# A change to a kernel

A Trainium2 kernel in Tile. Each change is traced through the code before it is run; then its result is given, and at the end why.

## The inputs

From the reference program:

~~~python
D_MODEL = 1024
BATCH = 1
SEQ = 1024
DEPTH = 1
A_HEADS = 8
A_HEAD_DIM = 64
A_WIDTH = A_HEADS * A_HEAD_DIM
IDX_HEADS = 8
IDX_DIM = 32
INDEX_TOPK = 256
SPARSE_Q_BLOCK = 64
N_BUCKETS = 32
MAX_DISTANCE = 128
B_HEADS = 4
B_KEY_DIM = 64
B_VAL_DIM = 128
B_KEY_WIDTH = B_HEADS * B_KEY_DIM
B_WIDTH = B_HEADS * B_VAL_DIM
GATE_RANK = 16
GATE_TEMP = 16.0
GLA_CHUNK = 64
MIX_WIDTH = A_WIDTH + B_WIDTH
PROJ_SPLITS = (A_WIDTH, A_WIDTH, A_WIDTH,
               IDX_HEADS * IDX_DIM, IDX_DIM, IDX_HEADS,
               B_KEY_WIDTH, B_KEY_WIDTH, B_WIDTH,
               GATE_RANK, B_WIDTH)
PROJ_WIDTH = 3 * A_WIDTH + IDX_HEADS * IDX_DIM + IDX_DIM + IDX_HEADS + 2 * B_KEY_WIDTH + B_WIDTH + GATE_RANK + B_WIDTH
N_GROUPS = 4
EXPERTS_PER_GROUP = 8
N_EXPERTS = N_GROUPS * EXPERTS_PER_GROUP
EXPERT_TOPK = 2
D_EXPERT = 256
EPS = 1e-6
kernel_name = "hymba_dsa_gla_hier_moe_layer"
_drawn_inputs = setup_inputs
def setup_inputs(seed: int = 0) -> dict:
    key = jax.random.key(seed)
    ks = jax.random.split(key, 20)
    f32 = jnp.float32
    nrm = lambda k, shape, scale: jax.random.normal(k, shape, f32) * scale
    return {
        "x": nrm(ks[0], (BATCH, SEQ, D_MODEL), 1.0),
        "norm1_g": 1.0 + nrm(ks[1], (DEPTH, D_MODEL), 0.01),
        "w_in": nrm(ks[2], (DEPTH, D_MODEL, PROJ_WIDTH), D_MODEL ** -0.5),
        "q_norm_g": 1.0 + nrm(ks[3], (DEPTH, A_HEAD_DIM), 0.01),
        "k_norm_g": 1.0 + nrm(ks[4], (DEPTH, A_HEAD_DIM), 0.01),
        "rel_bias": nrm(ks[5], (N_BUCKETS, A_HEADS), 0.5),
        "gla_gate_w2": nrm(ks[6], (DEPTH, GATE_RANK, B_KEY_WIDTH), GATE_RANK ** -0.5),
        "gla_gate_b": nrm(ks[7], (DEPTH, B_KEY_WIDTH), 0.1),
        "gla_out_norm_g": 1.0 + nrm(ks[8], (DEPTH, B_VAL_DIM), 0.01),
        "w_out": nrm(ks[9], (DEPTH, MIX_WIDTH, D_MODEL), MIX_WIDTH ** -0.5),
        "norm2_g": 1.0 + nrm(ks[10], (DEPTH, D_MODEL), 0.01),
        "w_router_group": nrm(ks[11], (DEPTH, D_MODEL, N_GROUPS), D_MODEL ** -0.5),
        "b_router_group": nrm(ks[12], (DEPTH, N_GROUPS), 0.01),
        "w_router_expert": nrm(ks[13], (DEPTH, D_MODEL, N_EXPERTS), D_MODEL ** -0.5),
        "b_router_expert": nrm(ks[14], (DEPTH, N_EXPERTS), 0.01),
        "w_exp_gate": nrm(ks[15], (DEPTH, N_EXPERTS, D_MODEL, D_EXPERT), D_MODEL ** -0.5),
        "w_exp_up": nrm(ks[16], (DEPTH, N_EXPERTS, D_MODEL, D_EXPERT), D_MODEL ** -0.5),
        "w_exp_down": nrm(ks[17], (DEPTH, N_EXPERTS, D_EXPERT, D_MODEL), D_EXPERT ** -0.5),
    }
def setup_inputs(seed=0):
    import zlib
    import numpy as np
    out = dict(_drawn_inputs(seed))
    spreads = {}
    factors = {'norm1_g': 2.768,
     'q_norm_g': 8.0,
     'k_norm_g': 8.0,
     'gla_out_norm_g': 4.208,
     'norm2_g': 3.089,
     'b_router_group': 4.868,
     'b_router_expert': 4.497}
    for name, (base, spread) in spreads.items():
        noise = np.random.default_rng([zlib.crc32(name.encode()), seed]).standard_normal(out[name].shape)
        drawn = base * np.exp(spread * noise) if base else spread * noise
        out[name] = __import__('jax').numpy.asarray(drawn.astype(out[name].dtype))
    for name, factor in factors.items():
        out[name] = (out[name] * factor).astype(out[name].dtype)
    return out
~~~

## The kernel

This version passes the check below. Parts that the changes do not touch are left out, as marked.

~~~python
from contextlib import ExitStack
from statistics import NormalDist
import numpy as np
import concourse.bass as bass
import concourse.tile as tile
from concourse import mybir
from concourse._compat import with_exitstack
F32 = mybir.dt.float32
F32R = mybir.dt.float32r
F16 = mybir.dt.float16
BF = mybir.dt.bfloat16
I32 = mybir.dt.int32
U8 = mybir.dt.uint8
AF = mybir.ActivationFunctionType
OP = mybir.AluOpType
AX = mybir.AxisListType
PSUM = bass.MemoryType.PSUM
DRAM = bass.MemoryType.DRAM
P = 128
S = 1024
D = 1024
NT = S // P
KC = D // P
EPS = 1e-6
QA, KA, VA, IQ, GLR, QB, KB, VB, RG = 0, 512, 1024, 1536, 2856, 1832, 2088, 2344, 2872
TOPK = 256
TARGET = 252.0
NSEARCH = 7
NROUND = 5
MASKE = ('GV', 'GV', 'GV', 'GV', 'GV', 'GV', 'GV', 'VV')
NEG = -1e30
MARK = -3e38
OUTSIDE = -2e38
MARK_T = -2.5e38
CAP = 96
NE = 32
WBUFS = 9
XBUFS = 2
MT = 1
H2 = 2
STEPS = (4, 9, 24, 46, 47)
SPLIT0 = 'GVGGGGGV'
HOLD = (0, 0, 1, 1, 2, 2, 2, 3)
AHEAD = (1, 4)
SLT = 4
RING = (4, 2)
LAG = 2
LAST = [(1, 29), (1, 30), (0, 31), (1, 31)]
DEEP = 4
MULT = ('VVVGGVVV', 'VVVVVVVV')
BY_VR = ('GVVVGVGV', 'GGVGGGGG')
BY_QKV = ('GGGGGGGG', 'GGGGGGGG')
THEN = ((0, 1), (-1,), (2,), ())
HELD = (12, 2, 3, 1)
FIRST = 2
AFTER = (3, 3, 4, 4, 4, 5, 5, 5, 6, 6, 7, 7)
GATE = (2, 2)
YLAST = 2
UNITS_U = 'VVVGVVVV'
UNITS_D = ' V V'
DELAY = 34
QK2 = 2
QKS = 1
QKE = 'VVGV'
SPLITO = 'GGGVGVGG'
OUTLAST = 6
RF = (0.8, 130)
SPLIT_AT = (0, 0, 0, 0, 0, 0, 0, 1)
OPAT = (0, 3)
SHARE = (None, (1, 1, 1, 1, 1, 1, 0.85, 1.3), (1, 1, 1, 1, 1, 1, 0.85, 1.3), (1, 1, 1, 1, 1, 1, 1, 1.3))
ROOM = (2.2, 2.8, 3.15, 3.3)
OROOM = (0, 0, 0, 6000, 6000, 6000, 6000, 6000, 0)
LOG_FLOOR = -21.0 * 16.0
LEVELS = (64, 32, 16, 8)
BUCKET_START = [0, 1, 2, 3, 4, 5, 6, 7, 8, 9, 10, 11, 12, 13, 14, 15, 16, 19, 21, 24, 27, 31, 35, 40, 46, 52, 59,
                67, 77, 87, 99, 113]
CF_ZQ = 0
CF_CS = CF_ZQ + 6
CF_TOK = CF_CS + 6
CF_IOTA8 = CF_TOK + NT
CF_FILL = CF_IOTA8 + 8
CF_STEP = CF_FILL + NT
CF_IDENT = CF_STEP + 4
CF_EPS = CF_IDENT + P
CF_N = CF_EPS + 2
CH_TRI = 0
CH_ONE = P
CH_IOTA = 2 * P
CH_N = CH_IOTA + NE
# ... lines 90 to 121 left out
def layer(ctx, tc, x, norm1_g, w_in, q_norm_g, k_norm_g, rel_bias, gla_gate_w2, gla_gate_b, gla_out_norm_g, w_out,
# ... lines 123 to 125 left out
    V, A, G, T = nc.vector, nc.scalar, nc.gpsimd, nc.tensor
    def f32(ap):
        return ap.bitcast(F32)
    A.preload_act_table_set("natural_log_exp_and_others")
    const = ctx.enter_context(tc.tile_pool(name="const", bufs=1, side="left"))
    p_psum = ExitStack()
    psum = p_psum.enter_context(tc.tile_pool(name="psum", bufs=2, space=PSUM))
    n_mm, n_tp = 3, 2
    dram = ctx.enter_context(tc.tile_pool(name="dram", bufs=1, space=DRAM))
    def ps_pj():
        return psum.tile([P, 512], F32, tag="pj", name="pj", bufs=2)
    def ps_tp():
        return psum.tile([P, 4, P], F32, tag="tp", name="tp", bufs=n_tp)
    def ps_mm():
        return psum.tile([P, 512], F32, tag="mm", name="mm", bufs=n_mm)
    def ps_po():
        return psum.tile([P, 512], F32, tag="po", name="po", bufs=1)
    def rsqrt(pool, y, ss, scale, bias, n, eng=None):
        e = eng or V
        u = pool.tile([P, n], F32, name="rs_u", tag=f"rs_u{n}")
        w = pool.tile([P, n], F32, name="rs_w", tag=f"rs_w{n}")
        A.activation(w, ss, AF.Ln, scale=scale, bias=eps[bias])
        A.activation(w, w, AF.Exp, scale=-0.5)
# ... lines 149 to 163 left out
    cf = const.tile([P, CF_N], F32, name="cf")
    nc.sync.dma_start(cf, con[:, :CF_N])
    ident = cf[:, CF_IDENT:CF_IDENT + P]
    eps = {EPS: cf[:, CF_EPS:CF_EPS + 1], 64 * EPS: cf[:, CF_EPS + 1:CF_EPS + 2]}
    ch = const.tile([P, CH_N], F16, name="ch")
    g1 = const.tile([P, KC], F32, name="g1")
    gs = const.tile([P, 5], F32, name="gs")
    gvo, gb, gqk, gk_ = gs[:, 0:1], gs[:, 1:3], gs[:, 3:4], gs[:, 4:5]
    rb = const.tile([32, 8], F32, name="rb")
    rstd = const.tile([P, NT], F32, name="rstd")
    nrstd = const.tile([P, NT], F32, name="nrstd")
    ssq = const.tile([P, NT], F32, name="ssq")
    h2d = dram.tile([S, D + NE], F32, name="h2d")
    skrow = dram.tile([8, 384], F32, name="skrow")
    skew = dram.tile([P, 8, 384], F32, name="skew")
    mixd = [dram.tile([P, KC, P], F32, name=f"mixd{t}") for t in range(NT)]
    rtp = ctx.enter_context(tc.tile_pool(name="rtp", bufs=1, side="left"))
    sel = rtp.tile([P, NT, NE], F16, name="sel")
    gates_k = rtp.tile([P, NT, NE], F32, name="gates_k")
    p_hold = ExitStack()
    hold = [p_hold.enter_context(tc.tile_pool(name=f"hold{i}", bufs=HOLD.count(i) * (i % 2 + 1), side="left"))
            for i in range(4)]
    def two_parts(t):
        pool = hold[HOLD[t]]
        if HOLD[t] % 2:
            return [pool.tile([P, D], F32R, name="w4", tag="w4") for _ in range(2)]
        w = pool.tile([P, 2, D], F32R, name="w8", tag="w8")
        return [w[:, 0], w[:, 1]]
    p_mask = ExitStack()
    mkp = p_mask.enter_context(tc.tile_pool(name="mkp", bufs=1, side="left"))
    gm = mkp.tile([P, 5, P], U8, name="gm")
    w2 = mkp.tile([16, 256], F32, name="w2")
    glr = mkp.tile([P, NT, 16], F32, name="glr")
    maskb = mkp.tile([P, NT * (NT + 1) // 2 * P], BF, name="maskb")
    def mask(t, a=0, b=None):
        o = t * (t + 1) // 2 * P
        return maskb[:, o + a:o + ((t + 1) * P if b is None else b)]
    p_h = ExitStack()
    wp = p_h.enter_context(tc.tile_pool(name="wp", bufs=WBUFS, side="right"))
    hT = []
    p2 = ExitStack()
    gqp = p2.enter_context(tc.tile_pool(name="gqp", bufs=10, side="right"))
    p1 = ExitStack()
    scp = p1.enter_context(tc.tile_pool(name="scp", bufs=1, side="left"))
    acc = {t: scp.tile([P, (t + 1) * P], F32, name=f"acc{t}") for t in range(2, NT)}
    p1b = ExitStack()
    idp = p1b.enter_context(tc.tile_pool(name="idp", bufs=2, side="left"))
    p1c = ExitStack()
    w1p = p1c.enter_context(tc.tile_pool(name="w1p", bufs=1, side="right"))
    def load_w(pieces, pool=None, width=384, by="GGGGGGGG"):
        wh, wl = [], []
        for kk in range(0, KC, 2):
            raw = wp.tile([P, 2, 384], F32, tag="wr", name="wr", bufs=3)[:, :, :width]
# ... lines 217 to 221 left out
            for k in range(2):
                a = (pool or wp).tile([P, width], F32R, tag=f"wh{kk + k}" if pool else "wh", name="wh")
                b = (pool or wp).tile([P, width], F32R, tag=f"wl{kk + k}" if pool else "wl", name="wl")
# ... lines 225 to 229 left out
    def project_steps(t, w, done, width=384):
        wh, wl = w
        ps = ps_pj()
        for k in range(KC):
            hh, hl = hT[t][0][:, k], hT[t][1][:, k]
            for i, (x_, y_) in enumerate(((hh, wh), (hh, wl), (hl, wh))):
                T.matmul(ps[:, :width], x_, y_[k], start=(k == 0 and i == 0), stop=(k == KC - 1 and i == 2))
                if k == KC - 1 and i == 2:
                    done(ps)
                yield width * 0.43
    def project(t, w, width=384):
        out_ = []
        for _ in project_steps(t, w, out_.append, width):
            pass
        return out_[0]
    def prepare(t):
        xt = idp.tile([P, D], F32, name="xt", tag="big", bufs=3)
        nc.sync.dma_start(xt, x[0, t * P:(t + 1) * P])
        hT.append([w.rearrange("p (k t) -> p k t", k=KC) for w in two_parts(t)])
        sq = idp.tile([P, D], BF, name="sq", tag="sq", bufs=1)
        for hf in range(2):
# ... lines 251 to 254 left out
            xs = idp.tile([P, 4, P], F32, name="xs", tag="xs")
# ... lines 256 to 259 left out
        A.activation(sq, xt, AF.Square, accum_out=ssq[:, c])
# ... lines 261 to 275 left out
    k4T = idp.tile([P, S], F32R, name="k4T", bufs=1)
    iww = idp.tile([P, NT, 8], F32, name="iww", bufs=1)
    q4Ts = {}
    prs = {}
    def index_evac(t, pj):
        pr = prs[t] = idp.tile([P, 312], F32, name="pr", tag="pr")
        A.activation(pr, pj[:, :312], AF.Copy, scale=rstd[:, t:t + 1])
        V.tensor_scalar(iww[:, t], pr[:, 288:296], 0.0625, None, op0=OP.mult)
    def index_operands(t):
        pr = prs[t]
        k4 = idp.tile([P, 2, 2, 32], F32R, name="k4", tag="k4")
# ... lines 287 to 295 left out
        q4 = idp.tile([P, 8, 2, 2, 32], F32R, name="q4", tag="q4", bufs=1)
# ... lines 297 to 301 left out
        q4T = idp.tile([P, 8, P], F32R, name="q4T", tag="q4T", bufs=3)
# ... lines 303 to 309 left out
    st = {n: scp.tile([P, 6], F32, name="st_" + n) for n in ("mean", "sd")}
    def score_sums(t):
        m = t * P
        j = slice(t - 2, t - 1)
        A.activation(mask(t, 0, m), acc[t][:, :m], AF.Copy, accum_out=st["mean"][:, j])
        G.tensor_scalar(st["mean"][:, j], st["mean"][:, j], 1.0 / m, None, op0=OP.mult)
        G.tensor_copy(mask(t, m), acc[t][:, m:])
        jk = idp.tile([P, D], BF, name="sq", tag="sq", bufs=1)
        A.activation(jk[:, :m], acc[t][:, :m], AF.Square, scale=m ** -0.5, accum_out=st["sd"][:, j])
    def score_steps(t):
        q4T = q4Ts[t]
        L = (t + 1) * P
        for h in range(8):
            rl = idp.tile([P, S], F32, name="rl", tag="big", bufs=3)
# ... lines 324 to 336 left out
    def qkv_load(p):
        c = p * P
        return load_w([(QB + c, P), (KB + c, P), (VB + 2 * c, P)], by=BY_QKV[p])
    def vr_load(p):
        c = p * P
        return load_w([(VB + 2 * c + P, P), (RG + 2 * c, 2 * P)], by=BY_VR[p])
    def evac_qkv(p, t, pj):
        gq[p, t] = gqp.tile([P, 384], F32, name="gq", tag="gq", bufs=9)
        A.activation(gq[p, t], pj[:, :384], AF.Copy, scale=rstd[:, t:t + 1])
    def evac_vr(p, t, pj):
        g = pools["gvp"].tile([P, 384], F32, name="gv", tag="gv", bufs=NT)
        gv[p, t] = g
        A.activation(g[:, :P], pj[:, :P], AF.Copy, scale=rstd[:, t:t + 1])
        e = g[:, P:]
        A.activation(e, pj[:, P:384], AF.Exp, scale=nrstd[:, t:t + 1])
        A.activation(e, e, AF.Ln, bias=1.0)
        A.activation(e, e, AF.Exp, scale=-1.0)
        V.scalar_tensor_tensor(e, pj[:, P:384], rstd[:, t:t + 1], e, op0=OP.mult, op1=OP.mult)
    def project_qkv(p, t, w):
        evac_qkv(p, t, project(t, w))
    def project_vr(p, t, w):
        evac_vr(p, t, project(t, w))
    for t in range(2, NT):
        prepare(t)
    craw = idp.tile([P, CH_N + 5 * P], F32, name="craw", tag="big", bufs=3)
# ... lines 362 to 367 left out
    def relative_bias():
        ps = ps_pj()
        T.matmul(ps[:8, :384], rb, bkt, start=True, stop=True)
        A.activation(sk, ps[:8, :384], AF.Copy, scale=-1.0)
        nc.sync.dma_start(skrow, sk)
        nc.sync.dma_start(skew, skrow[None].to_broadcast([P, 8, 384]))
    def filler():
# ... lines 375 to 381 left out
        pools["gvp"] = p2.enter_context(tc.tile_pool(name="gvp", bufs=1, side="right"))
# ... lines 383 to 415 left out
    glp = p2.enter_context(tc.tile_pool(name="glp", bufs=1, side="right"))
    srp = p1.enter_context(tc.tile_pool(name="srp", bufs=2, side="left"))
    st.update({n: srp.tile([P, 6], F32, name="st_" + n, bufs=1) for n in
               "v c lo hi clo chi num den w tmp".split()})
    gei = srp.tile([P, 6], I32, name="gei", bufs=1)
    lti = srp.tile([P, 6], I32, name="lti", bufs=1)
# ... lines 422 to 433 left out
    def search(it):
        for t in range(2, NT):
            j = t - 2
            jk = srp.tile([P, S], BF, name="jb", tag="jb")
# ... lines 438 to 467 left out
    nbad = const.tile([P, 1], F32, name="nbad")
    def search_end():
# ... lines 470 to 475 left out
        zero = srp.tile([P, P], F32, name="zero", tag="zero", bufs=1)
# ... lines 477 to 483 left out
    def make_mask(t):
        j = t - 2
        L = (t + 1) * P
        m8 = srp.tile([P, 8], F32, name="m8", tag="m8")
        k8 = srp.tile([P, 8], F32, name="k8", tag="k8")
        kp = srp.tile([P, 8], I32, name="kp", tag="kp")
        b1 = srp.tile([P, S], F32, name="b1", tag="jk")
# ... lines 491 to 497 left out
        b2 = srp.tile([P, S], F32, name="b2", tag="jk")
        V.match_replace(b2[:, :L], k8, b1[:, :L], MARK)
        V.tensor_scalar(mask(t), b2[:, :L], MARK_T, -NEG, op0=OP.is_gt, op1=OP.mult)
    st_s = [glp.tile([P, P], F32, name=f"st_s{p}") for p in range(2)]
    at = [glp.tile([P, 2, 2, P], F32, name=f"at{i}") for i in range(1)]
    for a in at:
        G.memset(a, 0.0)
    def halves(ap, h):
        v = ap.rearrange("p a t -> p (a t)").rearrange("p (n s) -> p n s", s=2 * h)
        return v[:, :, :h], v[:, :, h:]
    def by_head():
        return [ps_mm()[:, :2 * P].rearrange("p (i t) -> p i t", i=2) for _ in range(2)]
    stage, gla_out = {}, {}
    def run(g):
        for _ in g:
            pass
    def weave(main, fill):
        room = 0
        for ns in main:
            room += ns
            while room > 0:
                ns = next(fill, None)
                if ns is None:
                    room = 0
                    break
                room -= ns
    def gla1(p, u):
        ts = (2 * u, 2 * u + 1)
        tp = ps_tp()
        for i, t in enumerate(ts):
            T.transpose(tp[:, i], gq[p, t][:, 0:P], ident)
            T.transpose(tp[:, 2 + i], gq[p, t][:, P:2 * P], ident)
        qk = glp.tile([P, 4, P], F32, name="qk", tag="qk", bufs=2)
        A.activation(qk, tp, AF.Copy)
        qT, kTt = qk[:, 0:2], qk[:, 2:4]
        zp = ps_tp()
        for i, t in enumerate(ts):
            T.transpose(zp[:16, 2 + i], glr[:, t], ident)
        glT = glp.tile([16, 2, P], F32, name="glT", tag="glT")
        A.activation(glT, zp[:16, 2:4], AF.Copy)
        yield 700
        T.matmul(zp[:, 0:2].rearrange("p a t -> p (a t)"), w2[:, p * P:(p + 1) * P],
                 glT.rearrange("p a t -> p (a t)"), start=True, stop=True)
        zb = glp.tile([P, 2, P], F32, name="zb", tag="zb")
        l = glp.tile([P, 2, P], F32, name="l", tag="l")
        A.activation(zb, zp[:, 0:2], AF.Identity, bias=gb[:, p:p + 1])
        A.activation(l, zb, AF.Abs)
        A.activation(l, l, AF.Exp, scale=-1.0)
        A.activation(l, l, AF.Ln, bias=1.0)
# ... lines 547 to 549 left out
        b = glp.tile([P, 2, P], F32, name="b", tag="b")
        bc = glp.tile([P, 2, P], F32, name="bc", tag="bc")
# ... lines 552 to 554 left out
        dd = glp.tile([P, 6, 2, P], F32, name="dd", tag="dd", bufs=2)
        for i, h in enumerate(LEVELS):
            b0, b1 = halves(b, h)
            d0, d1 = halves(dd[:, i], h)
# ... lines 559 to 565 left out
        en = glp.tile([P, 2, P], F32, name="en", tag="en", bufs=2)
        A.activation(en, dd[:, 5], AF.Exp, scale=-0.0625)
        A.activation(dd, dd, AF.Exp, scale=0.0625)
        eb = glp.tile([P, 2, P], F32, name="eb", tag="eb", bufs=2)
        A.activation(eb, b, AF.Exp, scale=0.0625)
        el = glp.tile([P, 2], F32, name="el", tag="el", bufs=2)
        V.tensor_copy(el, eb[:, :, P - 1])
        on = [G if c == "G" else V for c in MULT[p]]
        for i, h in enumerate(LEVELS):
            e0, e1 = halves(dd[:, i], h)
            on[i].tensor_tensor(e0, halves(kTt, h)[0], e0, op=OP.mult)
            on[i].tensor_tensor(e1, halves(qT, h)[1], e1, op=OP.mult)
        kd, qd, qc, kc = dd[:, 4], eb, dd[:, 5], en
        on[4].tensor_tensor(kd, kTt, kd, op=OP.mult)
        on[5].tensor_tensor(qd, qT, qd, op=OP.mult)
        on[6].tensor_tensor(qc, qT, qc, op=OP.mult)
        on[7].tensor_tensor(kc, kTt, kc, op=OP.mult)
        stage[p, u] = dd, qd, qc, kc, kd, el
        yield 100
    def gla2(p, u):
        ts = (2 * u, 2 * u + 1)
        dd, qd, qc, kc, kd, el = stage.pop((p, u))
        a = at[0]
        rows = (slice(0, 64), slice(64, 128))
        for lv in range(5):
            pav = by_head()
            for i in range(2):
                for h in range(2):
                    if lv < 4:
                        n = LEVELS[lv]
                        T.matmul(pav[h][:, i, :64].rearrange("p (n s) -> p n s", s=n), dd[rows[h], lv, i],
                                 dd[rows[h], lv, i].rearrange("p (n s) -> p n s", s=2 * n)[:, :, n:],
                                 start=True, stop=True)
                    else:
                        T.matmul(pav[h][:, i], kc[rows[h], i], qc[rows[h], i], start=True, stop=True)
            for h in range(2):
                if lv < 4:
                    m = 64 // n
                    V.copy_predicated(
                        a[:, h].rearrange("p i (n s) -> p i n s", s=2 * n)[:, :, :, n:],
                        gm[:, lv].rearrange("p (n s) -> p n s", s=2 * n)[:, None, :, n:].to_broadcast([P, 2, m, n]),
                        pav[h][:, :, :64].rearrange("p i (n s) -> p i n s", s=n))
                else:
                    V.copy_predicated(a[:, h], gm[:, lv, None, :].to_broadcast([P, 2, P]), pav[h])
            yield 500
            if lv == 1 and p in gla_out:
                gla_out.pop(p)()
        tk = ps_tp()
        for i in range(2):
            T.transpose(tk[:, i], kd[:, i], ident)
        kt = glp.tile([P, 2, P], F32, name="kt", tag="kt")
        A.activation(kt, tk[:, 0:2], AF.Copy)
        yield 400
        po = by_head()
        s = st_s[p]
        for i, t in enumerate(ts):
            vals = (gq[p, t][:, 2 * P:], gv[p, t][:, :P])
            for h in range(2):
                T.matmul(po[h][:, i], a[:, h, i], vals[h], start=True, stop=(t == 0))
            for h in range(2):
                if t > 0:
                    T.matmul(po[h][:, i], qd[rows[h], i], s[rows[h]], start=False, stop=True)
            if t < NT - 1:
                pst = ps_tp()
                for h in range(2):
                    T.matmul(pst[rows[h], 0], kt[:, i, rows[h]], vals[h], start=True, stop=True)
                if t == 0:
                    V.tensor_copy(s, pst[:, 0])
# ... lines 634 to 636 left out
        ms = glp.tile([P, 4], F32, name="ms", tag="ms")
        sq = glp.tile([P, P], F32, name="gsq", tag="gsq")
        for i in range(2):
            for h in range(2):
                A.activation(sq, po[h][:, i], AF.Square, accum_out=ms[:, 2 * i + h:2 * i + h + 1])
        rsqrt(glp, ms, ms, 1.0 / P, 64 * EPS, 4)
        o = glp.tile([P, 4, P], F32, name="o", tag="qk", bufs=2).rearrange("p (i h) d -> p i h d", i=2)
        for i, t in enumerate(ts):
            for h in range(2):
                V.scalar_tensor_tensor(o[:, i, h], po[h][:, i], ms[:, 2 * i + h:2 * i + h + 1],
                                       gv[p, t][:, P + h * P:2 * P + h * P], op0=OP.mult, op1=OP.mult)
        def finish():
            tp = ps_tp()
            for i in range(2):
                for h in range(2):
                    T.transpose(tp[:, 2 * i + h], o[:, i, h], ident)
            oT = glp.tile([P, 4, P], F32, name="oT", tag="qk", bufs=2)
            A.activation(oT, tp, AF.Copy, scale=gvo)
            for i, t in enumerate(ts):
                nc.sync.dma_start(mixd[t][:, 4 + 2 * p:6 + 2 * p], oT[:, 2 * i:2 * i + 2])
        gla_out[p] = finish
    run(gla1(0, 0))
    search(0)
# ... lines 660 to 684 left out
    nb16 = const.tile([P, 1], F16, name="nb16")
# ... lines 686 to 688 left out
    flag = const.tile([1, 1], I32, name="flag")
    V.tensor_copy(flag, pf[0:1, 0:1])
    rv = nc.vector.value_load(flag[0:1, 0:1], min_val=0, max_val=6 * P)
    with tc.If(rv > 0):
        for t in range(2, NT):
            m8 = srp.tile([P, 8], F32, name="fm8", tag="m8")
# ... lines 695 to 700 left out
    ap1 = p_att.enter_context(tc.tile_pool(name="ap1", bufs=1, side="left"))
    kT = [ap1.tile([P, 2, S], F32R, name="kT0", tag="kT0"), None]
    va = [ap1.tile([P, NT, P], F32, name="va0", tag="va0"), None]
    bts = {}
    def load_bias(p, pool):
        bts[p] = pool.tile([P, 2, 256], F32, name="bt", tag="bt")
        for i in range(2):
            src = bass.AP(tensor=skew.tensor, offset=skew.offset + (2 * p + i) * 384 + 127,
                          ap=[[8 * 384 - 1, P], [1, 256]])
            nc.sync.dma_start(bts[p][:, i], src)
    def a_load(p):
        return load_w([(QA + p * P, P), (KA + p * P, P), (VA + p * P, P)])
    qparts, qk2s = {}, {}
    clock, due = [0], []
    def attention_norm(p, t, pj):
        qk = ap1.tile([P, 4, 64], F32, name="aqk", tag="aqk")
        A.activation(qk.rearrange("p h d -> p (h d)"), pj[:, :256], AF.Copy, scale=rstd[:, t:t + 1])
        A.activation(va[p % 2][:, t], pj[:, 256:384], AF.Copy, scale=rstd[:, t:t + 1])
        sq = ap1.tile([P, 4, 64], F32, name="asq", tag="asq")
        A.activation(sq, qk, AF.Square)
        sm = ap1.tile([P, 4], F32, name="asm", tag="asm")
        V.tensor_reduce(sm, sq, axis=AX.X, op=OP.add)
        rsqrt(ap1, sm, sm, 1.0 / 64, EPS, 4)
        qk2 = qk2s[p, t] = ap1.tile([P, 4, 2, 64], F32, name="qk2", tag="qk2", bufs=QK2)
# ... lines 725 to 727 left out
    def attention_operands(p, t):
        qk2 = qk2s.pop((p, t))
        tp = ps_tp()
        for h in range(4):
            T.transpose(tp[:, h], qk2[:, h].rearrange("p a d -> p (a d)"), ident)
        qp = ap1.tile([P, 2, 2, P], F32R, name="qp", tag="qp", bufs=8)
        qparts[p, t] = qp
        if QKS and p:
            qks = atp.tile([P, 4, P], F32, name="qks", tag="qks", bufs=QKS)
# ... lines 737 to 740 left out
            (A.copy if QKE[0] == "A" else eng[QKE[0]].tensor_copy)(qp[:, 0], qks[:, 0:2])
            (A.copy if QKE[1] == "A" else eng[QKE[1]].tensor_copy)(dst, qks[:, 2:4])
# ... lines 743 to 750 left out
    def attention_projections(p):
        w = a_load(p)
        for t in range(NT):
            if p == 3 and 0 < t <= OUTLAST + 1:
                split_out(t - 1, [wp.tile([P, 2, 384], F32, tag="wr", name="wr", bufs=3).rearrange(
                    "p k c -> p (k c)")[:, :512] for _ in range(2)])
            for ns in project_steps(t, w, lambda ps: attention_norm(p, t, ps)):
                yield ns
                clock[0] += 1
                if due and due[0] <= clock[0]:
                    due.pop(0)
                    attention_operands(*list(qk2s)[0])
                    yield 440
    def gla_fill(w):
        for t in range(4, NT):
            yield from project_steps(t, w, lambda ps: evac_vr(1, t, ps))
        load_bias(0, ap1)
        yield from attention_projections(0)
    def gla_main():
        for u in range(4):
            for ns in gla2(1, u):
                yield ns * ROOM[u]
            if u < 2:
                yield from gla1(1, u + 2)
# ... lines 775 to 778 left out
    run(fill)
    gla_out.pop(1)()
    p2.close()
    ap2 = p_att.enter_context(tc.tile_pool(name="ap2", bufs=1, side="left"))
    kT[1] = ap2.tile([P, 2, S], F32R, name="kT1")
    va[1] = ap2.tile([P, NT, P], F32, name="va1")
    atp = p_att.enter_context(tc.tile_pool(name="atp", bufs=2, side="left"))
    def scores(p, t, i, sums):
        L = (t + 1) * P
# ... lines 788 to 790 left out
        cb = atp.tile([P, 256], F32, name="cb", tag="cb")
        G.tensor_tensor(cb[:, :near], bts[p][:, i, 256 - near:], mask(t, far, L), op=OP.add)
        z = atp.tile([P, S], F32, name="z", tag="z", bufs=3)
        mx = atp.tile([P, 4], F32, name="mx", tag="mx", bufs=4)
        mn, j = 3e38, 0
        for c, n in key_chunks(t):
            ps = ps_mm()
            T.matmul(ps[:, :n], qp[:, 0, i], kT[p % 2][:, i, c:c + n], start=True, stop=False)
            T.matmul(ps[:, :n], qp[:, 1, i], kT[p % 2][:, i, c:c + n], start=False, stop=True)
            for a, b, add in ((c, min(c + n, far), mask(t)), (max(c, far), c + n, None)):
                if a < b:
                    add_ = mask(t, a, b) if add is not None else cb[:, a - far:b - far]
                    V.tensor_tensor_reduce(z[:, a:b], ps[:, a - c:b - c], add_, 1.0, mn, OP.add, OP.min,
                                           mx[:, j:j + 1])
                    mn, j = mx[:, j:j + 1], j + 1
        A.activation(z[:, :L], z[:, :L], AF.Exp, bias=mn, scale=-1.0, accum_out=sums[:, i:i + 1])
        return z
    def transpose_probs(t, z):
        pt = atp.tile([P, NT, P], F32, name="pt", tag="pt", bufs=3)
        for kb in range(0, t + 1, 4):
            n = min(4, t + 1 - kb)
            tp = ps_tp()
            for j in range(n):
                T.transpose(tp[:, j], z[:, (kb + j) * P:(kb + j + 1) * P], ident)
            if kb == 0:
                A.activation(pt[:, kb:kb + n], tp[:, :n], AF.Copy)
            else:
                V.tensor_copy(pt[:, kb:kb + n], tp[:, :n])
        return pt
    def values(p, t, pts, sums):
        po = ps_po()
        for kb in range(t + 1):
            for i in range(2):
                T.matmul(po[64 * i:64 * i + 64, :P], va[p % 2][:, kb, i * 64:i * 64 + 64], pts[i][:, kb],
                         start=(kb == 0), stop=(kb == t))
        T.transpose(po[:, P:2 * P], sums.rearrange("p i d -> p (i d)"), ident)
        by_row = atp.tile([P, P], F32, name="by_row", tag="by_row")
        A.activation(by_row, po[:, P:2 * P], AF.Copy)
        oa = atp.tile([P, P], F32, name="oa", tag="oa")
        V.tensor_tensor(oa, po[:, :P], by_row, op=OP.mult)
        nc.sync.dma_start(mixd[t][:, p], oa)
    def attend(sequence, before=None):
        for now in sequence + [None]:
            zs, pts = [], []
            if now:
                sums = atp.tile([P, 2], F32, name="sums", tag="sums")
            for i in range(2):
                if now:
                    zs.append(scores(*now, i, sums))
                    if i:
                        V.reciprocal(sums, sums)
                        wide = atp.tile([P, 2, 64], F32, name="wide", tag="wide")
# ... lines 843 to 853 left out
    def split_out(t, raw):
        for i, w in enumerate(two_parts(t)):
            k, c = t % 4 * 2 + i, t // 4
            nc.sync.dma_start(raw[i], w_out[0, k * P:(k + 1) * P, c * 512:c * 512 + 512])
            woh[k, c], wol[k, c] = w[:, :512], w[:, 512:]
            A.activation(woh[k, c], raw[i], AF.Copy)
            (G if SPLITO[t] == "G" else V).tensor_tensor(wol[k, c], raw[i], f32(woh[k, c]), op=OP.subtract)
# ... lines 861 to 882 left out
    mxp = p_mx.enter_context(tc.tile_pool(name="mxp", bufs=2, side="right"))
    g2b = mxp.tile([P, D], F32, name="g2b", bufs=1)
    g2 = mxp.tile([P, KC], F32, name="g2", bufs=1)
    wr = mxp.tile([P, KC, 36], F32, name="wr", bufs=1)
    rbias = mxp.tile([P, 36], F32, name="rbias", bufs=1)
# ... lines 888 to 895 left out
    tri, one = ch[:, CH_TRI:CH_TRI + P], ch[:, CH_ONE:CH_ONE + P]
    lacc = rtp.tile([P, 8, 4, 2, 3], F32, name="lacc")
    count = rtp.tile([P, NE], F16, name="count")
    pos = rtp.tile([P, NT, NE], F32, name="pos")
    ne = rtp.tile([P, NE], F32, name="ne")
    mine = rtp.tile([P, NE], I32, name="mine")
    idx = rtp.tile([P, NE], I32, name="idx")
    def positions(j, t):
        pl = ps_mm()
        T.matmul(pl[:, 64:64 + NE], tri, sel[:, t], start=True, stop=(j == 0))
        if j:
            T.matmul(pl[:, 64:64 + NE], one, count, start=False, stop=True)
        return pl
    def list_slots(j, t, pl, free):
        slot = mxp.tile([P, NE], F32, name="slot", tag="slot", bufs=1)
        V.scalar_tensor_tensor(slot, free, cf[:, CF_FILL + j:CF_FILL + j + 1], pl[:, 64:64 + NE], op0=OP.mult,
                               op1=OP.add)
        ge = mxp.tile([P, 4, NE], F16, name="lge", tag="lge", bufs=1)
        V.tensor_tensor(ge, slot[:, None, :].to_broadcast([P, 4, NE]),
                        cf[:, CF_STEP:CF_STEP + 4, None].to_broadcast([P, 4, NE]), op=OP.is_ge)
        low = mxp.tile([P, NE], F16, name="low", tag="low", bufs=1)
        V.scalar_tensor_tensor(slot, ge[:, 1], -32.0, slot, op0=OP.mult, op1=OP.add)
        V.scalar_tensor_tensor(slot, ge[:, 2], -32.0, slot, op0=OP.mult, op1=OP.add)
        V.tensor_scalar(low, slot, 1000.0, None, op0=OP.min)
        return ge, low
    def list_places(low):
        bb = mxp.tile([P, NE, 32], F16, name="bb", tag="bb", bufs=1)
        V.tensor_tensor(bb, low[:, :, None].to_broadcast([P, NE, 32]),
                        ch[:, None, CH_IOTA:CH_IOTA + 32].to_broadcast([P, NE, 32]), op=OP.is_equal)
        return bb
    def list_products(pl, bb, aa):
        plv = pl[:, 128:320].rearrange("p (b i s g) -> p b i s g", b=8, i=4, s=2)
        for b in range(8):
            T.matmul(plv[:, b], bb[:, 4 * b:4 * b + 4].rearrange("p e l -> p (e l)"),
                     aa[:, :, :, 4 * b:4 * b + 4].rearrange("p s g i -> p i s g"), start=True, stop=True)
        return plv
    def extend_count(j, t):
        if j:
            V.tensor_tensor(count, count, sel[:, t], op=OP.add)
        else:
            V.tensor_copy(count, sel[:, t])
    def extend_lists(j, t):
        pl = positions(j, t)
        extend_count(j, t)
        free = mxp.tile([P, NE], F32, name="free", tag="free", bufs=1)
        V.tensor_scalar(free, sel[:, t], -1.0, 1.0, op0=OP.mult, op1=OP.add)
        ge, low = list_slots(j, t, pl, free)
        V.tensor_copy(pos[:, t], pl[:, 64:64 + NE])
        bb = list_places(low)
        V.tensor_scalar(ge, ge, cf[:, CF_TOK + t:CF_TOK + t + 1], None, op0=OP.mult)
        aa = mxp.tile([P, 2, 3, NE], F16, name="aa", tag="aa", bufs=1)
# ... lines 947 to 956 left out
    def project_out(t):
        xt = xts[t] = mxp.tile([P, D], F32, name="xt2", tag="xt2", bufs=XBUFS)
        nc.sync.dma_start(xt, x[0, t * P:(t + 1) * P])
        mt = mxp.tile([P, KC, P], F32, name="mt", tag="mt", bufs=MT)
        mixed[t] = nc.sync.dma_start(mt, mixd[t])
        mhl = []
        for hf in range(2):
            m = mxp.tile([P, 2, 4, P], F32R, name="mhl", tag="mhl", bufs=2)
# ... lines 965 to 984 left out
    def transposed(x2, h2T, c, n):
        tp = ps_tp()
        for k in range(n):
            T.transpose(tp[:, k], x2[:, (c + k) * P:(c + k + 1) * P], ident)
        A.activation(h2T[:, c:c + n], tp[:, :n], AF.Copy)
    def router(pr, h2T, ks):
        for k in ks:
            T.matmul(pr[:, :36], h2T[:, k], wr[:, k], start=(k == 0), stop=(k == KC - 1))
    def route_tiles():
        h2T = mxp.tile([P, KC, P], F32, name="h2T", tag="h2T", bufs=1)
        h2 = mxp.tile([P, D + NE], F32, name="h2", tag="h2", bufs=H2)
        sm = mxp.tile([P, 16], F32, name="sm", tag="sm")
        lg = mxp.tile([P, 40], F32, name="lg", tag="lg")
        G.memset(lg[:, 4:8], OUTSIDE)
        return h2T, h2, sm, lg
    def select(t, pr, sm, lg):
        V.scalar_tensor_tensor(lg[:, 0:4], pr[:, 0:4], sm[:, 0:1], rbias[:, 0:4], op0=OP.mult, op1=OP.add)
        V.scalar_tensor_tensor(lg[:, 8:40], pr[:, 4:36], sm[:, 0:1], rbias[:, 4:36], op0=OP.mult, op1=OP.add)
        m8 = mxp.tile([P, 8], F32, name="gm8", tag="gm8")
        V.max(m8, lg[:, 0:8])
        V.memset(m8[:, 1:8], -MARK)
        mr = mxp.tile([P, 8], F32, name="mr", tag="mr")
        V.match_replace(mr, m8, lg[:, 0:8], MARK)
        V.tensor_scalar(mr, mr, MARK_T, NEG, op0=OP.is_gt, op1=OP.mult)
        em = mxp.tile([P, 4, 8], F32, name="em", tag="em")
# ... lines 1010 to 1012 left out
        k8 = mxp.tile([P, 8], F32, name="gk8", tag="gk8")
        V.max(k8, emf)
        V.memset(k8[:, 2:8], -MARK)
        mr2 = mxp.tile([P, NE], F32, name="mr2", tag="mr2")
# ... lines 1017 to 1019 left out
    def exponentials(m8, k8, emf, lg, sm):
        V.tensor_scalar(sm[:, 3:4], k8[:, 0:1], -1.0, None, op0=OP.mult)
        V.tensor_scalar(sm[:, 1:2], m8[:, 0:1], -1.0, None, op0=OP.mult)
        eg = mxp.tile([P, 4], F32, name="eg", tag="eg")
        ex = mxp.tile([P, NE], F32, name="ex", tag="ex")
        A.activation(ex, emf, AF.Exp, bias=sm[:, 3:4])
        A.activation(eg[:, 0:2], k8[:, 0:2], AF.Exp, bias=sm[:, 3:4], accum_out=sm[:, 4:5])
        A.activation(eg, lg[:, 0:4], AF.Exp, bias=sm[:, 1:2], accum_out=sm[:, 2:3])
        return ex
    def route(t):
# ... lines 1030 to 1047 left out
        nc.sync.dma_start(h2d[t * P:(t + 1) * P], h2)
    def then(stage):
        for n in THEN[stage]:
            if n < 0:
                nc.sync.dma_start(out[0, order[-1] * P:(order[-1] + 1) * P], xts[order[-1]])
            else:
                load_chunk(sum(HELD[:2]) + n)
    def finish_route(j, t):
# ... lines 1056 to 1068 left out
        junk = mxp.tile([P, D], F32, name="junk", tag="xt2", bufs=XBUFS)
# ... lines 1070 to 1072 left out
        w = mxp.tile([P, 1], F32, name="rs_wl", tag="rs_wl", bufs=1)
        u = mxp.tile([P, 1], F32, name="rs_ul", tag="rs_ul", bufs=1)
        A.activation(w, sm[:, 7:8], AF.Ln, scale=1.0 / D, bias=sm[:, 8:9])
        A.activation(w, w, AF.Exp, scale=-0.5)
# ... lines 1077 to 1088 left out
        free = mxp.tile([P, NE], F32, name="free", tag="free", bufs=1)
        V.tensor_scalar(free, sel[:, t], -1.0, 1.0, op0=OP.mult, op1=OP.add)
        by = mxp.tile([P, 2, NE], F16, name="by", tag="by", bufs=1)
# ... lines 1092 to 1098 left out
        aa = mxp.tile([P, 2, 3, NE], F16, name="aa", tag="aa", bufs=1)
        gd = mxp.tile([P, 3, NE], F16, name="gd", tag="gd", bufs=1)
# ... lines 1101 to 1128 left out
    def load(dst, src, size=1):
        ins = nc.sync.dma_start(dst, src)
        if len(loads) >= DEEP:
            tc.add_manual_dep(ins.ins, loads[-DEEP].ins.name, mybir.DependencyInfo(
                mybir.DependencyClass.Sync, mybir.DependencyReason.DATA), reason="in flight")
        loads.extend([ins] * size)
# ... lines 1135 to 1139 left out
    def load_chunk(n):
        if n >= len(chunks):
            return
        kind, e, h = chunks[n]
        w = raw[n] = ewps[held[n % len(held)]].tile([P, 2 * D], F32, name="w8", tag="w8")
        if kind:
            v, src = w.rearrange("p (c d) -> p c d", c=2), w_exp_down[0, e].rearrange("(p c) d -> p c d", c=2)
            for c in range(2):
                load(v[:, c], src[:, c])
        else:
            for i, u in enumerate((w_exp_gate, w_exp_up)):
                load(w[:, i * D:i * D + D], u[0, e, h * 512:h * 512 + 512].rearrange("(p k) f -> p (k f)", k=4))
    def routed():
        for j, t in enumerate(order[:-1]):
            yield from route(t)
            yield
            yield from extend_lists(j, t)
            yield
        yield from finish_route(NT - 1, order[-1])
    gdma = [None]
    side = routed()
    def finish():
        for j, t in enumerate(order):
            for n, _ in enumerate(project_out(t)):
                yield 216
                if n in STEPS and (j or n == STEPS[-1]):
                    next(side)
                    yield 500
    fill = finish()
    for j in range(NT + 1):
        room = 0
        n = slot[3 * NT + j]
        for t in range(OUTLAST + 1, NT):
            if SPLIT_AT[t] == j:
                raw_ = mxp.tile([P, D], F32, name="xt2", tag="xt2", bufs=XBUFS)
# ... lines 1175 to 1184 left out
    ewps.append(p7.enter_context(tc.tile_pool(name="ewp", bufs=HELD[0], side="left")))
    ewps.extend((hold[0], hold[2]))
    def split(pool, u, parts, engine):
        w = pool.tile([P, D], F32R, name="w4", tag="w4")
        hi, lo = w[:, :512], w[:, 512:]
        a, b = (hi, lo) if len(u.shape) == 2 else (v.rearrange("p (a f) -> p a f", a=2) for v in (hi, lo))
        A.activation(a, u, AF.Copy)
        (G if engine == "G" else V).tensor_tensor(b, u, f32(a), op=OP.subtract)
        parts.append((hi, lo))
    def pieces_up(w):
        v = w.rearrange("p (i k f) -> p k i f", i=2, k=4)
        return [v[:, k] for k in range(4)]
    def pieces_down(w):
        return [w[:, (c * 2 + n) * 512:][:, :512] for n in range(2) for c in range(2)]
    ups, downs, rings = {}, {}, []
    free_places = set()
    def done_with(n):
        if n >= FIRST:
            free_places.add(n)
        while min(free_places, default=-1) == next_free[0]:
            free_places.remove(next_free[0])
            load_chunk(next_free[0] + len(held))
            next_free[0] += 1
# ... lines 1208 to 1243 left out
    psum = p_psum.enter_context(tc.tile_pool(name="psum3", bufs=2, space=PSUM))
    n_mm, n_tp = 4, 2
    over = rtp.tile([1, 1], F32, name="over")
    V.tensor_reduce(over, ne[0:1], axis=AX.X, op=OP.max)
    overi = rtp.tile([1, 1], I32, name="overi")
# ... lines 1249 to 1251 left out
    ewps.append(p8.enter_context(tc.tile_pool(name="ewz", bufs=HELD[3], side="right")))
    exp_ = p8.enter_context(tc.tile_pool(name="exp", bufs=2, side="right"))
    def three(ps, x, y, first, last):
        T.matmul(ps, x[0], y[0], start=first, stop=False)
        T.matmul(ps, x[0], y[1], start=False, stop=False)
        T.matmul(ps, x[1], y[0], start=False, stop=last)
    def split_tokens(x, n):
        x["xT"] = exp_.tile([P, 2, KC, n], F32R, name="xT", tag="xT")
        for hf in range(2):
# ... lines 1261 to 1267 left out
            if hf and "e" in x:
                x["gate"] = exp_.tile([P, 1], F32, name="gate", tag="gate", bufs=3)[:n]
# ... lines 1270 to 1272 left out
    def up(x, n, parts, after=lambda: None):
        pu = ps_pj()
        for k in range(KC):
            three(pu[:n], (x["xT"][:, 0, k], x["xT"][:, 1, k]), parts[k], k == 0, k == KC - 1)
            after()
            if k == KC - 1:
                sl = x["sl"] = exp_.tile([P, 256], F32, name="sl", tag="sl", bufs=LAG + 1)
                A.activation(sl[:n], pu[:n, 0:256], AF.Silu)
                V.scalar_tensor_tensor(sl[:n], sl[:n], x["gate"], pu[:n, 256:512], op0=OP.mult, op1=OP.mult)
            yield
    def down(x, n, parts, store, after=lambda: None, done=lambda: None):
# ... lines 1284 to 1286 left out
        hT0 = exp_.tile([P, n], F32, name="hT0", tag="hT0")
        hTt = exp_.tile([P, 2, n], F32R, name="hTt", tag="hTt")
# ... lines 1289 to 1292 left out
        if x.get("e", 0) < NE - YLAST:
            y = exp_.tile([P, D], F32, name="y", tag="y", bufs=1)
        else:
            y = ewps[0].tile([P, 2 * D], F32, name="w8", tag="w8")[:, :D]
# ... lines 1297 to 1308 left out
    def fetch(e):
        xg = exp_.tile([P, D + NE], F32, name="xg", tag="xg", bufs=3)
        if e < 3:
            ins = G.indirect_dma_start(out=xg[:CAP], out_offset=None, in_=h2d[:],
                                       in_offset=bass.IndirectOffsetOnAxis(ap=idx[:CAP, e:e + 1], axis=0))
        else:
            ins = G.indirect_dma_start(out=xg[:CAP], out_offset=None, in_=h2d[:],
                                       in_offset=bass.IndirectOffsetOnAxis(ap=idxf[:CAP, e:e + 1], axis=0),
                                       bounds_check=S - 1, oob_is_err=False)
        return {"xg": xg, "e": e, "ins": ins}
    def store_to(e):
        def store(y):
            G.indirect_dma_start(out=out[0], out_offset=bass.IndirectOffsetOnAxis(ap=idx[:CAP, e:e + 1], axis=0),
                                 in_=y[:CAP], in_offset=None, compute_op=OP.add)
        return store
    idxf = exp_.tile([P, NE], I32, name="idxf", bufs=1)
    minef = exp_.tile([P, NE], F32, name="minef", bufs=1)
# ... lines 1326 to 1342 left out
    def step():
        next(unit, None)
# ... lines 1345 to 1368 left out
    wpool = p7.enter_context(tc.tile_pool(name="wpool", bufs=12, side="left"))
    exp_ = p7.enter_context(tc.tile_pool(name="exp_all", bufs=2, side="right"))
    nov = nc.values_load(overi[0:1, 0:1], min_val=0, max_val=S)
    god = dram.tile([NE, P, NT], F32, name="god")
    with tc.If(nov > CAP):
        gov = exp_.tile([P, NE, NT], F32, name="gov", bufs=1)
# ... lines 1375 to 1378 left out
        with tc.For_i(0, NE, 1) as e:
            wgu = exp_.tile([P, 2, 2 * D], F32, name="wgu", tag="wgu")
# ... lines 1381 to 1384 left out
            wd = exp_.tile([P, 2 * D], F32, name="wd", tag="wd")
# ... lines 1386 to 1392 left out
            ge = exp_.tile([P, NT], F32, name="ge", tag="ge")
            nc.sync.dma_start(ge, god[bass.ds(e, 1)].rearrange("o p t -> p (o t)"))
            for t in range(NT):
                x["xg"] = exp_.tile([P, D + NE], F32, name="xg", tag="xg", bufs=3)
                nc.sync.dma_start(x["xg"][:, :D], h2d[t * P:(t + 1) * P, :D])
                def store(y, t=t):
                    G.dma_start(out[0, t * P:(t + 1) * P], y, accum_op=OP.add)
# ... lines 1400 to 1405 left out
def key_chunks(t):
    L = (t + 1) * P
    if L <= 512:
        return [(0, L)]
    first = 384 if L in (640, 896) else 512
    return [(0, first), (first, L - first)]
_INS = ['x', 'norm1_g', 'w_in', 'q_norm_g', 'k_norm_g', 'rel_bias', 'gla_gate_w2', 'gla_gate_b', 'gla_out_norm_g',
        'w_out', 'norm2_g', 'w_router_group', 'b_router_group', 'w_router_expert', 'b_router_expert', 'w_exp_gate',
        'w_exp_up', 'w_exp_down']
def kernel(**inputs):
# ... lines 1416 to 1420 left out
    for name, a in named:
        arrays[f"in_{name}_dram"] = a
        args.append(nc.dram_tensor(f"in_{name}_dram", a.shape, mybir.dt.from_np(a.dtype), kind="ExternalInput").ap())
    args.append(nc.dram_tensor("out_0_dram", (1, S, D), F32, kind="ExternalOutput").ap())
# ... lines 1425 to 1429 left out
~~~

## The check

Each version is built for the chip and then run in the instruction-level simulator with its race detector on. The run must end, and the outputs must be finite and agree with the reference within bounds. A version can fail by a data race, a semaphore race, a deadlock, NaN or inf, wrong values, a read of memory that it has not written, or a refusal by the build. The simulator fills memory that was never written with NaN and refuses most reads of bytes that still belong to an earlier tile. Tile gives a tile its slot at its first write; tiles of one tag take their slots in the order in which the code first writes them, while other ready work may be reordered; a deadlock over slots is found when the kernel is built.

## Change 1, to the kernel above

~~~diff
--- before.py
+++ after.py
@@ -180,6 +180,7 @@
     rtp = ctx.enter_context(tc.tile_pool(name="rtp", bufs=1, side="left"))
     sel = rtp.tile([P, NT, NE], F16, name="sel")
     gates_k = rtp.tile([P, NT, NE], F32, name="gates_k")
+    pos = rtp.tile([P, NT, NE], F32, name="pos")
     p_hold = ExitStack()
     hold = [p_hold.enter_context(tc.tile_pool(name=f"hold{i}", bufs=HOLD.count(i) * (i % 2 + 1), side="left"))
             for i in range(4)]
@@ -507,7 +508,7 @@
         return v[:, :, :h], v[:, :, h:]
     def by_head():
         return [ps_mm()[:, :2 * P].rearrange("p (i t) -> p i t", i=2) for _ in range(2)]
-    stage, gla_out = {}, {}
+    stage, gla_out, glTs = {}, {}, {}
     def run(g):
         for _ in g:
             pass
@@ -531,11 +532,15 @@
         A.activation(qk, tp, AF.Copy)
         qT, kTt = qk[:, 0:2], qk[:, 2:4]
         zp = ps_tp()
-        for i, t in enumerate(ts):
-            T.transpose(zp[:16, 2 + i], glr[:, t], ident)
-        glT = glp.tile([16, 2, P], F32, name="glT", tag="glT")
-        A.activation(glT, zp[:16, 2:4], AF.Copy)
-        yield 700
+        if u < 2 or not p:
+            glT = (glp.tile([16, 2, P], F32, name="glT", tag="glT") if u < 2 else
+                   (gates_k, pos)[u - 2][:16].rearrange("p t e -> p (t e)").rearrange("p (a t) -> p a t", a=2))
+            for i, t in enumerate(ts):
+                T.transpose(zp[:16, 2 + i], glr[:, t], ident)
+            A.activation(glT, zp[:16, 2:4], AF.Copy)
+            glTs[u] = glT
+            yield 700
+        glT = glTs[u]
         T.matmul(zp[:, 0:2].rearrange("p a t -> p (a t)"), w2[:, p * P:(p + 1) * P],
                  glT.rearrange("p a t -> p (a t)"), start=True, stop=True)
         zb = glp.tile([P, 2, P], F32, name="zb", tag="zb")
@@ -610,21 +615,23 @@
             yield 500
             if lv == 1 and p in gla_out:
                 gla_out.pop(p)()
-        tk = ps_tp()
-        for i in range(2):
-            T.transpose(tk[:, i], kd[:, i], ident)
-        kt = glp.tile([P, 2, P], F32, name="kt", tag="kt")
-        A.activation(kt, tk[:, 0:2], AF.Copy)
-        yield 400
-        po = by_head()
+            if lv == 2:
+                tk = ps_tp()
+                for i in range(2):
+                    T.transpose(tk[:, i], kd[:, i], ident)
+                kt = glp.tile([P, 2, P], F32, name="kt", tag="kt")
+                A.activation(kt, tk[:, 0:2], AF.Copy)
+                yield 400
+        po = ps_po().rearrange("p (h i t) -> p h i t", h=2, i=2)
+        po = [po[:, 0], po[:, 1]]
         s = st_s[p]
         for i, t in enumerate(ts):
             vals = (gq[p, t][:, 2 * P:], gv[p, t][:, :P])
             for h in range(2):
-                T.matmul(po[h][:, i], a[:, h, i], vals[h], start=True, stop=(t == 0))
+                T.matmul(po[h][:, i], a[:, h, i], vals[h], start=(i == 0 and h == 0), stop=False)
             for h in range(2):
                 if t > 0:
-                    T.matmul(po[h][:, i], qd[rows[h], i], s[rows[h]], start=False, stop=True)
+                    T.matmul(po[h][:, i], qd[rows[h], i], s[rows[h]], start=False, stop=(i == 1 and h == 1))
             if t < NT - 1:
                 pst = ps_tp()
                 for h in range(2):
@@ -767,6 +774,7 @@
         load_bias(0, ap1)
         yield from attention_projections(0)
     def gla_main():
+        yield 4000
         for u in range(4):
             for ns in gla2(1, u):
                 yield ns * ROOM[u]
@@ -896,7 +904,6 @@
     tri, one = ch[:, CH_TRI:CH_TRI + P], ch[:, CH_ONE:CH_ONE + P]
     lacc = rtp.tile([P, 8, 4, 2, 3], F32, name="lacc")
     count = rtp.tile([P, NE], F16, name="count")
-    pos = rtp.tile([P, NT, NE], F32, name="pos")
     ne = rtp.tile([P, NE], F32, name="ne")
     mine = rtp.tile([P, NE], I32, name="mine")
     idx = rtp.tile([P, NE], I32, name="idx")
~~~

### Trace

1. The diff, hunk by hunk.
- Hunk 1: `pos` ([P, 8, 32] F32) is declared earlier, in `rtp`, beside `gates_k`.
- Hunk 2: a dictionary `glTs` is added.
- Hunk 3, `gla1`: for `u` = 2, 3 with `p` = 0, `glT` becomes a view of partitions 0 to 15 of `gates_k` or `pos`. For `p` = 1 with `u` ≥ 2 the two transposes, the copy and `yield 700` go, and `glTs[u]` is read.
- Hunk 4, `gla2`: the `kd` transposes and the `kt` copy move into the level loop at `lv == 2` (tags "tp", "kt").
- Hunk 4, continued: `po` moves from two "mm" tiles to one "po" tile; the `start` and `stop` flags change.
- Hunk 5: `gla_main` yields 4000 first.
- Hunk 6: the old declaration of `pos` goes.

2. Hunks 1, 2 and 6. `pos` holds 8 × 32 × 4 = 1024 bytes a partition. It is now first written in `gla1(0, 3)` instead of at routing. No total can be formed with the pools partly left out.

3. The new `glT` view. 8 × 32 = 256 elements regroup as [16, 2, 128], the shape of the old tile, F32, starting at partition 0 as `w2` does. ScalarE writes it from PSUM and TensorE reads it from SBUF: both legal. Is the cached value right for `p` = 1? It is the transpose of `glr[:, t]` for `ts` = (4, 5) or (6, 7), and no `p` enters it. The writer is `A.activation(glT, zp[:16, 2:4], AF.Copy)` in `gla1(0, 2)` and `gla1(0, 3)`. The readers `gla1(1, u + 2)` sit in `gla_main`, after the left-out lines 660 to 684, where the `p` = 0 calls are not printed; a missing one would raise a key error in tracing. For `u` < 2 each call rewrites `glTs[u]` before reading it. Routing writes `pos[:, t]` later in trace order, on the same tile, so Tile's write-after-read edge covers it.

4. `zp` for `p` = 1, `u` ≥ 2. Its first write is now the matmul into `zp[:, 0:2]` with `start=True`, 256 columns, all 128 partitions; the only printed read is `zp[:, 0:2]`. Columns 2:4 stay unwritten and unread.

5. The moved `tk` block. `kd` is `dd[:, 4]`, finished in `gla1`; levels 0 to 3 read `dd[..., lv, i]` and never write index 4. Tag "tp" has two slots: `finish` takes one at `lv == 1`, released by the `oT` copy, and `tk` takes one at `lv == 2`, released by the `kt` copy. Tag "kt" has one slot; the earlier `kt` is last read by the `pst` matmuls of the previous `gla2`, traced before. No slot cycle forms here.

6. `po` layout. One [P, 512] F32 tile is 2 KiB, one bank. Columns are h × 256 + i × 128: (h0, i0) 0:128, (h0, i1) 128:256, (h1, i0) 256:384, (h1, i1) 384:512. Tag "po" has one slot; from the second `gla2` call on, the previous holder's last readers are the `Square` activations and the `scalar_tensor_tensor` into `o`. `o` needs a "qk" slot as before, and the new tile's first write comes after those lines in trace order. The PSUM total is unchanged at 2 + 2 + 3 + 1 = 8 banks, as `values` already uses "po".

7. Written-bits. The Trainium skill, page "PSUM — Partial Sum Buffer", states that a first matmul clears the bits of the whole bank on the quadrants written, and that later matmuls overwrite where the bit is clear and add where it is set. Trip `u` = 0: (h0, i0) has `start=True` and covers 128 partitions, so all bits clear. (h1, i0) overwrites 256:384; t = 0 skips the state matmuls. At i = 1, (h0) and (h1) overwrite 128:256 and 384:512, then the two `qd` matmuls add. Trips `u` = 1 to 3 differ only in that i = 0 also adds. Columns are disjoint and only one start falls in the bank. The arithmetic of the flags holds, given in-order landing. The ScalarE and VectorE reads follow the last matmul, and Tile orders two engines on one bank of a tile.

8. The state matmuls: `T.matmul(po[h][:, i], qd[rows[h], i], s[rows[h]], ...)` with `rows = (slice(0, 64), slice(64, 128))`. For h = 0 the operands start at partition 0, for h = 1 at partition 64, with K = 64 each. The Trainium skill, page "TensorE: Matmul & The Clock Gate", states that the row position follows the operands' start partition and that matmuls in distinct row groups run concurrently. These are two row tiles of one tiling mode. Before the change `by_head()` gave each h its own `ps_mm()` tile, hence its own bank. Now both outputs lie in one bank on all four quadrants: first at `gla2(0, 0)`, i = 1, t = 1, columns 128:256 and 384:512.

9. Does anything separate the pair? The loop `for h in range(2)` issues them back to back, with no yield and no instruction between. Their columns are disjoint, so no data dependency joins them, and Tile gives two TensorE instructions queue order only. Both wait on the same `V.tensor_copy(s, pst[:, 0])`, so the second has no wait of its own. The Trainium skill, page "PSUM — Partial Sum Buffer", warns that different row tiles may not reach one bank at the same time, that software must synchronise them, and that such writes of four or more columns raised the collision error; these write 128. No printed line closes this, and it recurs for every t from 1 to 7 and both p.

10. The `pst` matmuls use all 128 rows and write partitions 0:64 and 64:128: column tiles on different quadrants, unchanged by the diff.

11. Yields. `yield 4000` lets `weave` trace about 4000 / (384 × 0.43) ≈ 25 projection matmuls first, and the removed `yield 700` shifts the weave the other way. `gla2(1, u)` reads `gv[1, t]` for t = 4 to 7 from `gla_fill`; the head start brings those writers earlier. The driver at lines 775 to 778 is left out, as are parts of `gla1` and `gla2`.

12. Weighing. The cached `glT`, the moved `tk` and the accumulation flags each close on printed lines. The weave shift is a possible risk that cannot be summed. The pair in steps 8 and 9 is present on every schedule, first at t = 1 of `gla2(0, 0)`. The forecast is a PSUM bank conflict between two unordered row-tile writes into the single "po" bank, reported as a data race.

Verdict before the run: it fails with a data race (chance of passing: 17 in 100).

### Result

The version failed with a data race.

~~~text
PsumBankConflict: PSUM bank conflict (core 0): PE WRITE(po_2095) and the earlier PE WRITE(po_2095) both use PSUM bank 7, partitions 0-31, and nothing orders them: the earlier instruction is PE instruction #895 and engine PE is only synchronized with PE instructions through #886. PSUM collision: two Tensor Engine matmuls from different row tiles (stationary operands at SBUF partitions 0 and 64, tiling mode 64x128) write the same PSUM bank quadrant (partitions 0-127 and 0-127) without ordering. The PE array runs different row tiles of one tiling mode concurrently; on trn2 this is NRT error 1004 (PSUM_COLLISION) at 4 or more fp32 columns per matmul and silently wrong sums at 1-2 columns.
Prior Instruction I-2104 :  PE Matmult out=[dt.float32@po_2095_set+128:[[512, 128], [1, 128]]] in=[dt.float32@st_s0_1836_set:[[128, 64], [1, 128]], dt.float32@eb_1881_set+128:[[256, 64], [1, 128]]] start_tensor_calc=False stop_tensor_calc=False tile_size=(64, 128) tile_position=(0, 0) 
Current Instruction I-2105 :  PE Matmult out=[dt.float32@po_2095_set+384:[[512, 128], [1, 128]]] in=[dt.float32@st_s0_1836_set+8192:[[128, 64], [1, 128]], dt.float32@eb_1881_set+16512:[[256, 64], [1, 128]]] start_tensor_calc=False stop_tensor_calc=True tile_size=(64, 128) tile_position=(64, 0)  update:S[PE_49]+=9
~~~

## Trying a fix

Steps 8 and 9 found this: I-2104 and I-2105 are the h = 0 and h = 1 `qd` matmuls, row tiles (0, 0) and (64, 0), writing `po` columns 128 and 384 of bank 7. Each head needs its own bank.

~~~diff
--- before.py
+++ after.py
@@ -623,14 +623,13 @@
                 A.activation(kt, tk[:, 0:2], AF.Copy)
                 yield 400
-        po = ps_po().rearrange("p (h i t) -> p h i t", h=2, i=2)
-        po = [po[:, 0], po[:, 1]]
+        po = [f()[:, :2 * P].rearrange("p (i t) -> p i t", i=2) for f in (ps_po, ps_mm)]
         s = st_s[p]
         for i, t in enumerate(ts):
             vals = (gq[p, t][:, 2 * P:], gv[p, t][:, :P])
             for h in range(2):
-                T.matmul(po[h][:, i], a[:, h, i], vals[h], start=(i == 0 and h == 0), stop=False)
+                T.matmul(po[h][:, i], a[:, h, i], vals[h], start=True, stop=(t == 0))
             for h in range(2):
                 if t > 0:
-                    T.matmul(po[h][:, i], qd[rows[h], i], s[rows[h]], start=False, stop=(i == 1 and h == 1))
+                    T.matmul(po[h][:, i], qd[rows[h], i], s[rows[h]], start=False, stop=True)
             if t < NT - 1:
                 pst = ps_tp()
~~~

Head 0 keeps the "po" bank and head 1 takes one "mm" bank, so row tiles 0 and 64 never share one. Each (h, i) group opens and closes itself; a second start clears bits only after the first group has finished. The total stays at 8 banks, and `po` holds one "mm" slot against two before the change. A slot cycle looks unlikely; a hidden fault in the cached `glT` or the longer weave remains the main risk. Chance of passing: 82 in 100.

The patched version passed the check.

The pass bears out the forecast: separate live banks cure the fault. "so row tiles 0 and 64 never share one" holds only for live tiles: "mm" slots rotate between heads, each reuse waiting for the last reads. Given up are the single "po" tile, with one "mm" slot taken back, and the one-start flags. The other hunks passed together, none alone; the patched version was not run on a chip.

## Why change 1 failed

The rule stands in the message and on the page cited in step 9: matmuls from different row tiles of one tiling mode run concurrently and may not reach one bank quadrant at the same time, whatever their columns. Before the change `by_head()` protected these lines, with one `ps_mm()` tile per head. A chip would be harmed: at 128 columns, above the four named, both sources give collision error 1004 (not run on a chip).

The trace in hindsight. Steps 8 and 9 decided it, and both hold. Steps 3 and 11 rested on left-out lines (the `p` = 0 calls, the weave driver), and step 2 left the space sum open. Step 12 is wrong that the cached `glT` closes on printed lines: step 3 needed the `p` = 0 calls, which are left out. The failing run already reached the simulator, so the pools fit and no `glTs` key was missing. The patched version keeps the cached `glT`, the moved `tk` block and `yield 4000`, and its pass settles them together for the check. The single-start flags of step 7 were never run to an output.

To carry over. When several PSUM tiles are merged into one bank, list the operand start partitions of every matmul that writes it: matmuls from different row tiles of one tiling mode can collide in a bank quadrant even on disjoint columns unless a wait or an explicit drain orders them, and queue order alone does not separate them.
